# A change to a kernel

A Trainium2 kernel in raw Bass. Each change is traced through the code before it is run; then its result is given, and at the end why.

## The inputs

From the reference program:

~~~python
D_MODEL = 1024
BATCH = 1
SEQ = 1024
DEPTH = 2
DEC_BATCH = 8
DEC_SEQ = 8
PAST_LEN = 2048
PAGE_SIZE = 128
N_EVEN = (DEPTH + 1) // 2
N_ODD = DEPTH // 2
HEAD_DIM = 64
NSA_HEADS = 8
NSA_KV_HEADS = 2
NSA_GROUP = NSA_HEADS // NSA_KV_HEADS
CMP_BLOCK = 64
SEL_BLOCK = CMP_BLOCK
CMP_HIDDEN = 64
SEL_TOPK = 16
NSA_WINDOW = 512
SEL_FORCE = 1.0e4
SSM_HEADS = 8
SSM_HEAD_DIM = 64
SSM_D_INNER = SSM_HEADS * SSM_HEAD_DIM
SSM_GROUPS = 2
SSM_STATE = 128
SSM_CONV = 4
SSM_CHUNK = 128
SSM_CONV_DIM = SSM_D_INNER + 2 * SSM_GROUPS * SSM_STATE
SWA_HEADS = 16
SWA_KV_HEADS = 2
SWA_GROUP = SWA_HEADS // SWA_KV_HEADS
SWA_WINDOW = 128
FFN_HIDDEN = -(-8 * D_MODEL // (3 * 256)) * 256
Q_BLK = 128
RMS_EPS = 1e-6
NSA_WIDTH = NSA_HEADS * HEAD_DIM
NSA_KV_WIDTH = 2 * NSA_KV_HEADS * HEAD_DIM
EVEN_SPLITS = (NSA_WIDTH, NSA_KV_WIDTH, NSA_KV_WIDTH, NSA_KV_WIDTH, 3 * NSA_HEADS, SSM_D_INNER, SSM_CONV_DIM, SSM_HEADS)
EVEN_PROJ = sum(EVEN_SPLITS)
F32 = jnp.float32
~~~

The reference program's inputs, by name, type and shape:

~~~text
x_prompt: float32 [1, 1024, 1024]
x_sample: float32 [8, 8, 1024]
cache_nsa_cmp_kv: float32 [1, 160, 128, 2, 2, 64]
cache_nsa_slc_kv: float32 [1, 160, 128, 2, 2, 64]
state_nsa_win_kv: float32 [1, 8, 512, 2, 2, 64]
state_ssm: float32 [1, 8, 8, 64, 128]
state_ssm_conv: float32 [1, 8, 3, 1024]
state_swa_kv: float32 [1, 8, 128, 2, 2, 64]
page_table: int32 [8, 16]
norm_mix: float32 [2, 1024]
norm_ffn: float32 [2, 1024]
norm_final: float32 [1024]
w_in_even: float32 [1, 1024, 2848]
w_out_even: float32 [1, 1024, 1024]
cmp_pe_k: float32 [1, 64, 64]
cmp_w1_k: float32 [1, 64, 64, 64]
cmp_w2_k: float32 [1, 64, 64]
cmp_pe_v: float32 [1, 64, 64]
cmp_w1_v: float32 [1, 64, 64, 64]
cmp_w2_v: float32 [1, 64, 64]
ssm_conv_w: float32 [1, 4, 1024]
ssm_conv_b: float32 [1, 1024]
ssm_dt_bias: float32 [1, 8]
ssm_a_log: float32 [1, 8]
ssm_d: float32 [1, 8]
ssm_norm: float32 [1, 512]
w_in_odd: float32 [1, 1024, 1280]
w_out_odd: float32 [1, 1024, 1024]
swa_sinks: float32 [1, 16]
w_gate_up: float32 [2, 1024, 5632]
w_down: float32 [2, 2816, 1024]
~~~

## The kernel

This version passes the check below. Parts that the changes do not touch are left out, as marked.

~~~python
from contextlib import ExitStack
import numpy as np
import concourse.bass as bass
from concourse import mybir
F32 = mybir.dt.float32
F32R = mybir.dt.float32r
I32 = mybir.dt.int32
ALU = mybir.AluOpType
ACT = mybir.ActivationFunctionType
AX_X = mybir.AxisListType.X
P = 128
HALF = 64
# ... lines 13 to 20 left out
NT = PT + 1
PAST = 2048
PAGE = 128
NPAGE = PAST // PAGE
# ... lines 25 to 31 left out
PCB = SEQ // BLK
# ... lines 33 to 68 left out
STAGES = ["mix", "dense"]
END = {name: 4 * (n + 1) for n, name in enumerate(STAGES)}
def slopes(n):
    return 2.0 ** (-8.0 * np.arange(1, n + 1) / n)
def constants():
# ... lines 74 to 76 left out
    c["ident"] = np.eye(P)
# ... lines 78 to 99 left out
    bp = np.arange(NB // 2)
# ... lines 101 to 142 left out
        self.engine, self.sem, self.n = engine, sem, 0
# ... lines 144 to 147 left out
def build(nc, d, const):
    ctx = ExitStack()
    with ctx:
# ... lines 151 to 153 left out
        def sem(name):
            if name not in sems:
                sems[name] = ctx.enter_context(nc.semaphore(name))
            return sems[name]
# ... lines 158 to 187 left out
        kvt = at(kv2, NT, 512)
# ... lines 189 to 203 left out
        ident = sb("ident", [P, P])
# ... lines 205 to 225 left out
        ps = ctx.enter_context(nc.psum_tensor("ps", [P, 8, 512], F32))
# ... lines 227 to 264 left out
        dense = []
# ... lines 266 to 282 left out
        def ffn_panels(l):
            for kind, f, e in FSTEPS:
                if kind == "up":
                    dense.append(lambda w, k=f: [(w[:, :, s * P:(s + 1) * P],
# ... lines 287 to 289 left out
                for c in range(0, D_MODEL, n):
                    dense.append(lambda w, f=f, e=e, c=c, n=n: [
                        (w.rearrange("p a b -> p (a b)").rearrange("p (k n) -> p k n", n=n), w_dn[l][:, f:e, c:c + n])])
        for m in range(4):
            dense.append(out_panel0(m))
        ffn_panels(0)
        dense.append(query_panel(w_in1, R1, 0))
        dense.append(lambda w: [(w[:, :, :], w_in1[:, :, 1024:1280])])
        for rp in range(1, 4):
            dense.append(query_panel(w_in1, R1, rp))
        DENSE0 = len(dense)
        for m in range(4):
            dense.append(out_panel1(m))
        ffn_panels(1)
        w_kv0 = at(w0 - 256, KC, WCOL + 32)
        def totals(pieces, slots):
            total, out = [0] * slots, []
            for n, p in enumerate(pieces):
# ... lines 308 to 310 left out
        w_count, wd_count = totals(panels, SLOTS), totals(dense, WSLOTS)
        wd_ready = [sem(f"wd_ready{k}") for k in range(WSLOTS)]
        dense_done = []
        class Engine:
            def __init__(self, e, ns, chain):
                self.e, self.ns, self.stage, self.panel, self.seen = e, ns, 0, 0, [0, 0]
                self.dense = 0
                self.chain = Chain(e, sem(f"chain_{chain}")) if chain else None
                self.count = {}
# ... lines 320 to 324 left out
            def after(self, name, n=1):
                v = self.count.get(name, 0)
                self.count[name] = v + n
# ... lines 328 to 374 left out
        kcp, vcp = cst[:, 480:480 + PCB], cst[:, 496:624]
# ... lines 376 to 390 left out
        loads = {
# ... lines 392 to 399 left out
            "ident_in": [(ident[:], const["ident"])],
# ... lines 401 to 403 left out
            "pe_in": [(xg[0][b * BLK:(b + 1) * BLK, 1 + PT, kv * P + g * HD:kv * P + (g + 1) * HD], d[n][0])
                      for kv, n in enumerate(("cmp_pe_k", "cmp_pe_v")) for b in range(2) for g in range(G)],
# ... lines 406 to 413 left out
        def load(e, name, after=None):
# ... lines 415 to 426 left out
        def tile_n(i):
            return P if i < PT else TS
        def toks(i):
            return slice(i * P, i * P + tile_n(i))
        rs_flat = rstd[:].rearrange("p a b -> p (a b)")[:, 0:T]
        PIECES = [("kv", m, i) for m in range(3) for i in range(NT)]
# ... lines 433 to 437 left out
        def by_act(p):
            kind, _, i = PIECES[p]
# ... lines 440 to 454 left out
        class Pieces:
            def __init__(self, pe, E):
                self.pe, self.E, self.n = pe, E, 0
            def __call__(self, count=1):
                for _ in range(count):
                    self.one()
            def one(self):
# ... lines 462 to 470 left out
                for k in range(KC):
                    if kind == "kv":
                        n = WCOL if u else WCOL + 32
                        mm = nc.tensor.matmul(out[0:tile_n(i), 0:n], hT[:, k, toks(i)], self.w[:, k, 0:n],
# ... lines 475 to 482 left out
        class Evict:
            def __init__(self, e, act):
                self.e, self.act, self.n = e, act, 0
            def __call__(self, count=1):
                for _ in range(count):
                    p, (kind, u, i) = self.n, PIECES[self.n]
                    self.n += 1
                    if by_act(p) != self.act:
                        continue
                    self.e.wait_ge(sem("piece"), p + 1)
                    done = sem("piece_out_act" if self.act else "piece_out_dve")
                    copy = nc.scalar.copy if self.act else nc.vector.tensor_copy
                    src = ps[:, piece_bank(p)]
                    if kind in "xqz":
                        a, b = SPLIT[i]
                        src = src[:, 0:b - a]
                    if kind == "kv":
                        n = tile_n(i)
                        dst = kvt[0:n, i, (u - 1) * 256:u * 256] if u else cmp_raw[:, i] if i < PT else cmp_new
                        if u == 0:
                            copy(gd[0:n, i], src[0:n, WCOL:WCOL + 32])
                        copy(dst, src[0:n, 0:WCOL]).then_inc(done, 1)
                    elif kind == "q":
                        nc.scalar.mul(qT[:, u, a:b], src, HD ** -0.5).then_inc(done, 1)
                    elif kind == "z":
                        copy(zT[:, u, a:b], src).then_inc(done, 1)
                    elif b > SEQ:
                        copy(xbc[:, u, XPAD + a:XPAD + SEQ], src[:, 0:SEQ - a])
# ... lines 511 to 516 stand in the diff
            def raw_pe(i):
                n = tile_n(i)
                x_loaded(pe, i)
                if i:
                    pe.wait_ge(sem("x_raw"), i)
                for c in range(KC):
                    mm = nc.tensor.transpose(ps[:, 2 + c // 4, (c % 4) * n:(c % 4 + 1) * n],
                                             xin[i][0:n, c * P:(c + 1) * P], ident[0:n, 0:n])
                mm.then_inc(sem("raw_tr"), 1)
            def normed_pe(i):
                n = tile_n(i)
                pe.wait_ge(sem("x_normed"), i + 1)
                if i:
                    pe.wait_ge(sem("h_tile"), i)
                for c in range(KC):
                    mm = nc.tensor.transpose(ps[:, c // 4, (c % 4) * n:(c % 4 + 1) * n],
                                             xn[i % 2][0:n, c * P:(c + 1) * P], ident[0:n, 0:n])
                mm.then_inc(sem("normed_tr"), 1)
            for step in range(NT + 2):
                if step == 1:
                    normed_pe(0)
                if step < NT:
                    raw_pe(step)
                if 2 <= step <= NT:
                    normed_pe(step - 1)
                if step == 1:
                    loaded(pe, "setup_in")
                    step_wait(pe, "dve", "ones")
                    nc.tensor.transpose(ps[:, 6, 0:84], rows84, ident[0:84, 0:84])
# ... lines 546 to 559 left out
            for c in range(XC):
                nc.tensor.transpose(ps[:, 2, c * 24:(c + 1) * 24], conv_in[:, c * P:(c + 1) * P], ident[0:24, 0:24])
# ... lines 562 to 582 left out
            for c in range(XC):
                mm = nc.tensor.transpose(ps[0:27, 4 + c // 4, (c % 4) * P:(c % 4 + 1) * P], conv_pack[:, c], ident[:])
# ... lines 585 to 617 left out
        def values_pe(pe, batch):
            first, last = BATCH[batch]
            step_wait(pe, "dve", f"keys{batch}")
            for s in range((last - first) // NPAGE):
                mm = nc.tensor.transpose(ps[0:NCB, 2 + s // 4, (s % 4) * P:(s % 4 + 1) * P],
                                         vcT[batch][:, s * NCB:(s + 1) * NCB], ident[:])
            mm.then_inc(sem("front_pe"), 1)
        def front_dve(dve, E):
# ... lines 626 to 644 left out
            for step in range(NT + 2):
                if step < NT:
                    i, n = step, tile_n(step)
# ... lines 648 to 655 left out
                if 1 <= step <= NT:
                    i, n = step - 1, tile_n(step - 1)
# ... lines 658 to 730 left out
        def keys_dve(dve, E, batch):
# ... lines 732 to 737 left out
            if batch == 0:
                v.tensor_copy(kcp.rearrange("p (n b) -> p n b", b=2), got[:, 0, 1:1 + PT])
                for b in range(2):
                    v.tensor_copy(vcp.rearrange("p (h n b) -> p h n b", h=8, b=2)[:, :, :, b],
# ... lines 742 to 745 left out
        def values_dve(dve, E, batch):
            s0, s1 = BATCH[batch][0] // NPAGE, BATCH[batch][1] // NPAGE
            step_wait(dve, "pe", f"values{batch}")
            for k, s in enumerate(range(s0, s1, 4)):
# ... lines 750 to 752 left out
        def front_act(act, E):
# ... lines 754 to 758 left out
            def root(i):
                n = tile_n(i)
# ... lines 761 to 765 left out
            for step in range(NT + 2):
                if step < NT:
                    i, n = step, tile_n(step)
# ... lines 769 to 833 left out
        def front_pool(pool, E):
# ... lines 835 to 860 left out
            store(pool, rows(d["slc_prompt"][0, 0]).rearrange("(i p) n -> p i n", p=P), kvt[:, 0:PT, 0:256])
            store(pool, d["slc_sample"][0].rearrange("b t a g e -> (b t) (a g e)"), kvt[0:TS, PT, 0:256])
            store(pool, rows(d["win_prompt"][0, 0]).rearrange("(i p) n -> p i n", p=P), kvt[:, 4:PT, 256:512])
            for b in range(NB):
                store(pool, rows(d["win_sample"][0, b])[WIN0 - DL:], kvt[b * DL:(b + 1) * DL, PT, 256:512])
# ... lines 866 to 880 left out
        def w1_load(e, q):
            n = q % W1_CHUNKS * EQ
            for kv, w in enumerate(("cmp_w1_k", "cmp_w1_v")):
# ... lines 884 to 890 left out
        def page_loads(e, pool_view, slot, first, count, semaphore):
            pages = [e.value_load(table[0:1, first + i:first + i + 1], min_val=0, max_val=159) for i in range(count)]
            for i, page in enumerate(pages):
# ... lines 894 to 896 left out
        def numbered_pages(e, batch, first, numbers):
            for p, page in enumerate(numbers, first):
# ... lines 899 to 907 left out
        def front_sp(sp, weights):
            load(sp, "ident_in")
            for i in range(NT):
                src = d["x_prompt"][0, i * P:(i + 1) * P] if i < PT else d["x_sample"].rearrange("b t n -> (b t) n")
                sp.dma_start(xin[i][0:tile_n(i)], src).then_inc(sem(f"x_in{(i + 1) // 2}"), 16)
# ... lines 913 to 938 left out
        def ssm_pe(pe, E, piece):
            def before(c):
                n, t, k = tile_n(c), toks(c), order_of(c)
# ... lines 942 to 944 left out
                for j in range(4):
                    nc.tensor.transpose(ps[0:n, 0, j * P:(j + 1) * P], xc[:, j, t], ident[:])
                for g in range(G):
                    nc.tensor.transpose(ps[0:n, 1, g * P:(g + 1) * P], xc[:, 4 + g, t], ident[:])
# ... lines 949 to 969 left out
            for b in range(NB + 1):
                if b < NB:
                    for j in range(4):
                        mm = nc.tensor.transpose(ps[:, 4 * (1 - b % 2), j * P:(j + 1) * P], s0_in[:, b, j], ident[:])
# ... lines 974 to 993 left out
                if j in (1, 3):
                    piece()
            pe.wait_ge(sem("s_new"), 4)
            before(0)
            for c in range(PT):
                n, s = P, (c + 1) % 2
                if c == 0:
                    piece(1)
                if c + 1 < PT:
                    before(c + 1)
                if c == 1:
                    scores_pe(pe)
                piece(SSM_PIECES[c] - (c == 0))
                pe.wait_ge(sem("ssm_ops"), c + 2)
                if c:
                    pe.wait_ge(sem("ssm_post_out"), c)
                for g in range(G):
                    nc.tensor.matmul(ps[:, 4, g * 256:(g + 1) * 256], m_bt[s][0:n, g], m_xw[s][0:n, 4 * g:4 * g + 4],
                                     start=True, stop=True)
                for h in range(SH):
                    out = ps[h % 2 * HD:(h % 2 + 1) * HD, 5, h // 2 * P:h // 2 * P + n]
                    if c:
# ... lines 1016 to 1021 stand in the diff
            mm.then_inc(sem("front_pe"), 1)
        def scores_pe(pe):
            for p in range(FIRST["z"] - 2, FIRST["z"]):
                piece_evicted(pe, p)
            for i in range(PT):
                for r in range(R0):
                    for g in range(G):
                        o = (i * R0 + r) * PCB
                        half = slice(g * HD, (g + 1) * HD)
                        mm = nc.tensor.matmul(ps[:, 6 + g, o:o + PCB], qT[half, r, toks(i)], kcp[half], start=True, stop=True)
            mm.then_inc(sem("front_pe"), 1)
            step_wait(pe, "dve", "kc_added")
        def ssm_dve(dve, E):
            v, ch = nc.vector, E.chain
            def operands(c):
                n, t, k = tile_n(c), toks(c), order_of(c)
                s = k % 2
                dve.wait_ge(sem("ssm_pre"), k + 1)
                if k >= 3:
                    dve.wait_ge(sem("ssm_post_out"), k - 2)
                v.tensor_tensor(m_xdt[s][0:n], ps[0:n, 0].rearrange("p (h e) -> p h e", h=SH),
                                dtok[0:n, c, 0:8].unsqueeze(2).to_broadcast([n, SH, HD]), ALU.mult)
# ... lines 1044 to 1069 left out
            def output(c):
                n, t = tile_n(c), toks(c)
# ... lines 1072 to 1138 left out
        def ssm_act(act, E, evict):
            def operands(c):
                n, k = tile_n(c), order_of(c)
# ... lines 1142 to 1201 left out
        UNITS = [(r, i, br) for r in range(R0) for i in range(PT) for br in range(2)]
        VA = HD + 2
        def v_of(br, i, g):
            c = 256 * br + P + g * HD
            return kvt[:, i, c:c + HD]
        def key_tiles(u):
            _, i, br = UNITS[u]
# ... lines 1209 to 1213 left out
            edges = [n * c // k for c in range(k + 1)]
            return list(zip(edges, edges[1:]))
        first_chunk = [0]
        for u in range(len(UNITS)):
            first_chunk.append(first_chunk[-1] + len(chunks(u)))
        def scores(u, g):
            n = key_tiles(u)[1]
            b = 2 * g + (UNITS[u][2] if n <= 4 else 0)
            return ps[:, b:b + 2 if n > 4 else b + 1].rearrange("p b c -> p (b c)")[:, 0:n * P]
        def attn_pool(pool, E):
            pool.wait_ge(stored, 16 * stores[0])
            pool.wait_ge(sem("kt_s"), 1)
            for b in range(2):
                window_load(pool, b)
            for ri in range(len(UNITS) // 2):
                r, i, _ = UNITS[2 * ri]
                o = oN[:, r, toks(i)]
                pool.wait_ge(sem("at_o"), ri + 1)
                E.chain(nc.gpsimd.tensor_tensor(ob[ri % 2][:, 0], ob[ri % 2][:, 0], ob[ri % 2][:, 1], ALU.add))
                pool.wait_ge(sem("at_base"), ri + 1)
                nc.gpsimd.tensor_tensor(o, o, ob[ri % 2][:, 0], ALU.add).then_inc(sem("at_oT"), 1)
        def window_load(e, b):
# ... lines 1236 to 1253 stand in the diff
            mm.then_inc(sem("front_pe"), 1)
            pe.wait_ge(sem("kt_s"), 1)
            pe.wait_ge(sem("kt_w"), 1)
            n_units = len(UNITS)
            def score(u):
                r, i, br = UNITS[u]
                j0, n = key_tiles(u)
                big = n > 4 or u > 0 and key_tiles(u - 1)[1] > 4
                if u >= (1 if big else 2):
                    pe.wait_ge(sem("at_scored"), 2 * u if big else 2 * u - 2)
                for a in range(0, n * P, 512):
                    b = min(a + 512, n * P)
                    for g in range(G):
                        half = slice(g * HD, (g + 1) * HD)
                        mm = nc.tensor.matmul(scores(u, g)[:, a:b], qT[half, r, toks(i)],
                                              (kS, kW)[br][half, j0 * P + a:j0 * P + b], start=True, stop=True)
                mm.then_inc(sem("at_qk"), 1)
            def turn(u, c):
                k = first_chunk[u] + c
                j, e = chunks(u)[c]
                for g in range(G):
                    if c == 0:
# ... lines 1276 to 1278 left out
                    for b in range(j, e):
                        mm = nc.tensor.transpose(ps[:, 4 + g, (b - j) * P:(b - j + 1) * P],
                                                 sp3[u % 3][:, g, b * P:(b + 1) * P], ident[:])
                    mm.then_inc(sem(f"at_tr{g}"), 1)
            def compressed(ri):
                r, i, _ = UNITS[2 * ri]
# ... lines 1285 to 1303 left out
            def factors(ri):
                pe.wait_ge(sem("at_s"), ri + 1)
                for br in range(2):
                    for g in range(G):
                        k = 4 * (ri % 2) + 2 * br + g
                        mm = nc.tensor.matmul(ps[g * HD:(g + 1) * HD, 6 + ri % 2, (2 + br) * P:(3 + br) * P],
                                              scal[:, k:k + 1].to_broadcast([P, HD]), ident[:], start=True, stop=True)
# ... lines 1311 to 1329 left out
            for k, (a, b) in enumerate(SPLIT):
# ... lines 1331 to 1340 left out
        def attn_dve(dve, E):
            v, ch = nc.vector, E.chain
            dve.wait_ge(sem("kt_tr"), 1)
# ... lines 1344 to 1352 left out
            def score(u, g):
                _, i, br = UNITS[u]
# ... lines 1355 to 1363 left out
            def factor_rows(ri):
                r, i, _ = UNITS[2 * ri]
# ... lines 1366 to 1416 left out
        def attn_act(act, E):
            act.wait_ge(sem("kt_tr"), 2)
# ... lines 1419 to 1429 left out
            def base(ri):
                r, i, _ = UNITS[2 * ri]
# ... lines 1432 to 1456 left out
        ROW_AT = (23040, 38424, 16896, 17920, 40056)
        WKEYS_AT = ((0, 0), (1, 0), (2, 0), (3, 0), (4, 0), (0, 0), (3, 0), (1, 1))
        WVALS_AT = ((0, 1), (1, 1), (2, 1), (3, 1), (4, 1), (1, 0), (2, 0), (0, 1))
# ... lines 1460 to 1464 left out
        win_k, win_v, _ = halves(ROW_AT, WKEYS_AT, WVALS_AT, 4)
# ... lines 1466 to 1494 left out
        NEW_S = kvt[0:TS, PT, 0:256]
        NEW_W = kvt[0:TS, PT, 256:512]
# ... lines 1497 to 1499 left out
        dgroups = key_groups(0, [0])
        for p in range(NPAIR):
            dgroups += key_groups(p, range(1, 5))
            if p == 0:
                dgroups += key_groups(1, [0])
            else:
                if p >= 2:
                    dgroups.append(("o", p - 2, 0))
                dgroups += [("p", p - 1, j) for j in range(6)]
                if p + 1 < NPAIR:
                    dgroups += key_groups(p + 1, [0])
        dgroups += [("o", 2, 0)] + [("p", NPAIR - 1, j) for j in range(6)] + [("o", 3, 0)]
        def turned(e, b):
            e.wait_ge(sem("dt_tr"), dgroups.index(("k", b, 4)) + 1)
        def copied_by(kind, j):
            return "dve" if kind == "p" and j % 2 == 0 else "act"
        def group_copied(e, k):
            name = copied_by(dgroups[k][0], dgroups[k][2])
            e.wait_ge(sem(f"dt_cp_{name}"), sum(copied_by(o[0], o[2]) == name for o in dgroups[:k + 1]))
# ... lines 1519 to 1540 left out
        def page_numbers(e, kind, b):
            _, pages = nc.values_load_multi_w_load_instructions(table[0:1, b * NPAGE:(b + 1) * NPAGE], [kind],
# ... lines 1543 to 1546 left out
        def dec_pages(e, b, pages):
            for j, page in enumerate(pages):
                e.dma_start(both_halves(page_at[b], j), page_of(slc_halves, page)).then_inc(seq_in(b), 16)
        def dec_pool(pool, E):
# ... lines 1551 to 1561 left out
            pool.wait_ge(sem("dt_cp_dve"), sum(copied_by(o[0], o[2]) == "dve" for o in dgroups))
        def dec_pe(pe, E):
# ... lines 1564 to 1575 left out
            def group(kind, b, j):
                k = done[0]
                assert dgroups[k] == (kind, b, j)
                done[0] += 1
                if k >= 2:
                    group_copied(pe, k - 2)
                return ps[:, 6 + k % 2]
            def turn_keys(b, j):
                if j == 0:
                    pe.wait_ge(seq_in(b), 16 * NPAGE * (1 if b == NB - 1 else 1 + SEQ_SLOT[:b].count(SEQ_SLOT[b])))
                if j == 4:
                    pe.wait_ge(sem(f"win_in{SEQ_SLOT[b]}"), 32 * (1 + SEQ_SLOT[:b].count(SEQ_SLOT[b])))
                bank = group("k", b, j)
                for i in range(4):
                    src = page_k[b][:, 4 * j + i] if j < 4 else win_k[b][:, i]
                    mm = nc.tensor.transpose(bank[:, i * P:(i + 1) * P], src, ident[:])
# ... lines 1592 to 1595 left out
            def score_pair(p, j):
                pair = [(b, slice(b % 2 * HD, (b % 2 + 1) * HD)) for b in (2 * p, 2 * p + 1)]
                group_copied(pe, dgroups.index(("k", 2 * p + 1, j)))
# ... lines 1599 to 1608 left out
            def values(bp):
                pe.wait_ge(sem("dt_e"), bp + 1)
                for j in range(6):
                    bank = group("p", bp, j)
                    if j < 5:
                        for i in range(4):
                            src = ds[:, 8 * j + 2 * i:8 * j + 2 * i + 2].rearrange("p a b -> p (a b)") if j < 4 \
                                else dw[:, i * P:(i + 1) * P]
                            mm = nc.tensor.transpose(bank[:, i * P:(i + 1) * P], src, ident[:])
                    else:
                        nc.tensor.transpose(bank[0:TS, 0:P], ds[:, NCB], ident[:])
                        nc.tensor.transpose(bank[0:TS, P:2 * P], dw[:, WIN0:], ident[:])
                        mm = nc.tensor.transpose(bank[0:NCB, 2 * P:3 * P], pc[:, bp], ident[:])
                    mm.then_inc(sem("dt_tr"), 1)
                if bp + 1 < NB // 2:
                    pe.wait_ge(sem("dt_read"), 2 * bp + 3)
                if bp:
                    pe.wait_ge(sem("dt_ob"), bp)
                for k in (done[0] - 2, done[0] - 1):
                    group_copied(pe, k)
                pair = [(b, slice(b % 2 * HD, (b % 2 + 1) * HD)) for b in (2 * bp, 2 * bp + 1)]
                selected, window, compressed = (slice(k * P, (k + 1) * P) for k in (1, 2, 3))
                for j in range(NPAGE):
                    for b, c in pair:
                        nc.tensor.matmul(ps[c, 5, selected], pts[:, j, c], page_v[b][:, j], start=j == 0, stop=False)
                for b, c in pair:
                    nc.tensor.matmul(ps[c, 5, selected], ptx[:, 0, c], NEW_S[:, P:], start=False, stop=True)
                if bp + 2 < NPAIR:
                    turn_pair(bp + 2, 0)
                for j in range(4):
                    for b, c in pair:
                        nc.tensor.matmul(ps[c, 5, window], pts[:, NPAGE + j, c], win_v[b][:, j], start=j == 0, stop=False)
                for b, c in pair:
                    nc.tensor.matmul(ps[c, 5, window], ptx[:, 1, c], NEW_W[:, P:], start=False, stop=True)
                for b, c in pair:
# ... lines 1644 to 1651 stand in the diff
                for j in range(5):
                    if j < 4:
                        turn_pair(p, j + 1)
                    elif p == 0:
                        turn_pair(1, 0)
                    if p == 0 and j == 0:
                        pe.wait_ge(sem("dt_dve"), 2)
                    if p == 0 and j == 2:
                        pe.wait_ge(sem("dt_dve"), 1)
                    if p == 0 and j == 4:
                        pe.wait_ge(sem("dt_dve"), 4)
                    if p == 1 and j in (0, 4):
                        pe.wait_ge(sem("dt_read"), 1 + j // 4)
                    if p >= 2 and j == 0:
                        pe.wait_ge(sem("dt_read"), 2 * p)
                    if p >= 2 and j == 4:
                        pe.wait_ge(sem("dt_ob"), p - 1)
                    score_pair(p, j)
                    if p == 0 and j == 0:
                        pe.wait_ge(sem("dt_dve"), 3)
                        for bp in range(NPAIR):
                            mm = nc.tensor.matmul(ps[:, 5, 256:256 + NCB], pair_sum[:, 96 - 32 * bp:224 - 32 * bp], pc[:, bp],
                                                  start=bp == 0, stop=bp == NPAIR - 1)
                        mm.then_inc(sem("dt_c"), 1)
                    if p == 0 and j == 3:
                        pe.wait_ge(sem("dt_dve"), 5)
                        nc.tensor.matmul(ps[:, 5, 384:512], pair_back, sel_bd.rearrange("p b n -> p (b n)"), start=True, stop=True)\
                            .then_inc(sem("dt_c"), 1)
                if p >= 2:
                    turn_out(p - 2)
                if p:
                    values(p - 1)
# ... lines 1684 to 1689 stand in the diff
                act.wait_ge(sem("dt_tr"), k + 1)
                if p:
                    act.wait_ge(sem("dt_qk"), 5 * (p - 1) + j + 1)
                nc.scalar.copy(kt[b % 2][:, 4 * j:4 * j + 4], ps[:, 6 + k % 2].rearrange("p (a b) -> p a b", a=4))\
                    .then_inc(sem("dt_cp_act"), 1)
        def copy_probs(e, copy, which, bp):
            for j in range(6):
                if copied_by("p", j) != which:
                    continue
                k = dgroups.index(("p", bp, j))
                e.wait_ge(sem("dt_tr"), k + 1)
                if bp:
                    e.wait_ge(sem("dt_pv"), bp)
                b4 = ps[:, 6 + k % 2].rearrange("p (a b) -> p a b", a=4)
                if j < 5:
                    i = copy(pts[:, 4 * j:4 * j + 4], b4)
                else:
                    copy(ptx[:, 0:2], b4[0:TS, 0:2])
                    i = copy(ptx[0:NCB, 2], b4[0:NCB, 2])
                i.then_inc(sem(f"dt_cp_{which}"), 1)
        def dec_act(act, E):
            DS_PART = ((0, 16), (16, NCB + 1))
            def exp_selected(bp, k):
# ... lines 1713 to 1755 left out
        def copy_out(act, bp):
            k = dgroups.index(("o", bp, 0))
# ... lines 1758 to 1766 left out
        def dec_dve(dve, E):
# ... lines 1768 to 1770 left out
            for k, (a, b) in enumerate(SPLIT):
# ... lines 1772 to 1819 left out
            for bp in range(NB // 2):
# ... lines 1821 to 1829 left out
                if bp:
                    dve.wait_ge(sem("dt_tr"), dgroups.index(("p", bp - 1, 5)) + 1)
# ... lines 1832 to 1875 left out
        def split_weights(pool, E, count):
            for _ in range(count):
                n = E.dense
                E.dense += 1
                s = n % WSLOTS
                last = n == len(dense) - 1
                if last:
                    pool.wait_ge(sem("w_end"), 16)
                else:
                    pool.wait_ge(wd_ready[s], wd_count[n])
                raw, lo = w_raw[s], w_lo[s]
                if last:
                    raw, lo = w_raw_end, w_lo_end
                    pool.wait_ge(*dense_done[n - WSLOTS])
                E.chain(nc.gpsimd.tensor_copy(w_hi[s], raw))
                nc.gpsimd.tensor_tensor(lo, raw, w_hi[s].bitcast(F32), ALU.subtract).then_inc(w_split, 1)
        def split_panel(pe, E, cols):
            n = E.dense
            E.dense += 1
            pe.wait_ge(w_split, n + 1)
            lo = w_lo[n % WSLOTS] if n < len(dense) - 1 else w_lo_end
# ... lines 1897 to 1899 left out
        def split_unit(pe, E, s, n, w_of, x_of, before=None):
            E.unit_start(s)
            order = [(kind, k) for k in range(n) for kind in ("hh", "hl", "lh")]
            for m, (kind, k) in enumerate(order):
# ... lines 1904 to 1907 left out
                for j, (a, b) in enumerate(SPLIT):
                    mm = nc.tensor.matmul(ps[:, 3 * s + j, 0:b - a], w, x[:, a:b], start=m == 0, stop=m == len(order) - 1)
            mm.then_inc(unit_ready[s], 1)
        def lead_pair(pe, E, w_of, x_of, before, between=None):
            parts = [[(kind, k) for k in range(KC) for kind in ("hh", "lh")], [("hl", k) for k in range(KC)]]
            for part, order in enumerate(parts):
                for s in range(2):
                    if part == 0:
                        E.unit_start(s)
                    for m, (kind, k) in enumerate(order):
# ... lines 1918 to 1921 left out
                        for j, (a, b) in enumerate(SPLIT):
# ... lines 1923 to 1928 left out
        def lead_down(pe, E, n, w_of, x_of, made):
            early = max(n - 2, 1)
            for s, chunks in ((0, range(n - 1)), (1, range(early)), (0, (n - 1,)), (1, range(early, n))):
                if 0 in chunks:
                    E.unit_start(s)
                for k in chunks:
                    made(k)
                    (wh, wl), (xh, xl) = w_of(s, k), x_of(k)
                    for m, (w, x) in enumerate(((wh, xh), (wh, xl), (wl, xh))):
                        for j, (a, b) in enumerate(SPLIT):
# ... lines 1939 to 1952 left out
        def sums_pe(pe, E):
            pe.wait_ge(sem("acc_done"), E.after("acc_done") + 1)
# ... lines 1955 to 1957 left out
        def late_sums_pe(pe, E, tokens=False):
# ... lines 1959 to 1963 left out
        def token_sums_pe(pe, E):
            for i in range(NT):
                mm = nc.tensor.matmul(ps[0:tile_n(i), 7, i:i + 1], acc_sq[:, toks(i)], ones[:, 0:1], start=True, stop=True)
            mm.then_inc(sem("token_sums"), 1)
        def sums_act(act, E):
# ... lines 1969 to 1972 left out
            act.wait_ge(sem("sums"), E.count["sums"])
# ... lines 1974 to 1990 left out
        def residual_dve(dve, E, g0=None, split=True, at_once=False, back=False):
            v = nc.vector
            def add_square(u):
# ... lines 1994 to 1998 left out
                if u == KC - 1:
                    dve.sem_inc(sem("acc_done"), 1)
# ... lines 2001 to 2004 left out
            for u in range(KC):
                E.unit_wait(u % 2)
                if back and u in [a for a, _ in X_BACK]:
                    dve.wait_ge(sem("x_back"), 16 * ([a for a, _ in X_BACK].index(u) + 1))
                for j, (a, b) in enumerate(SPLIT):
# ... lines 2010 to 2049 left out
        def ffn_pe(pe, E, final=False):
# ... lines 2051 to 2084 left out
        def ffn_act(act, E):
            sums_act(act, E)
            for kind, k, _ in FSTEPS:
# ... lines 2088 to 2092 left out
        def ffn_dve(dve, E, g0, split):
            v = nc.vector
            for kind, k, e in FSTEPS:
                if kind == "up":
# ... lines 2097 to 2100 left out
                    for j, (p, q) in enumerate(SPLIT):
# ... lines 2102 to 2107 left out
                    for j, (p, q) in enumerate(SPLIT):
# ... lines 2109 to 2121 left out
        def proj1_pe(pe, E):
            first = parts_ready(pe, E, "h_hi", "h_lo")
            for kind, r in Q_UNITS:
# ... lines 2125 to 2140 left out
                for i in range(NT):
                    s, t, n = i % 2, toks(i), tile_n(i)
                    E.unit_start(s)
                    for k in range(KC):
                        for m, (x, w) in enumerate(((h_hi, hi), (h_lo, hi), (h_hi, lo))):
# ... lines 2146 to 2149 left out
        def keys1_pe(pe, tiles):
            for i in tiles:
                n = tile_n(i)
                mm = nc.tensor.transpose(ps[:, 6 + i // 4 % 2, (i % 4) * P:(i % 4) * P + n], kvt1[0:n, i, 0:P], ident[0:n, 0:n])
            mm.then_inc(sem("kt1_tr"), 1)
        def proj1_act(act, E):
# ... lines 2156 to 2158 left out
            for i in range(0, NT, 2):
                E.unit_wait(0)
                n = tile_n(i)
# ... lines 2162 to 2167 left out
        def proj1_dve(dve, E):
# ... lines 2169 to 2171 left out
            for kind, r in Q_UNITS:
                if kind == "q":
                    for s in range(2):
                        E.unit_wait(s)
                        for j, (a, b) in enumerate(SPLIT):
# ... lines 2177 to 2206 left out
        POS = {kind: n for n, (kind, _) in enumerate(items) if kind != "unit"}
# ... lines 2208 to 2218 left out
        def swa_pe(pe, E):
# ... lines 2220 to 2222 left out
            for n in range(N1 + 4):
# ... lines 2224 to 2241 left out
                if u is not None:
                    r, i2 = U1[u]
                    after_attn(pe, "exp", u + 1)
                    for ii in range(2):
                        if u:
                            pe.wait_ge(sem(f"sw_copied{ii}"), u)
                        for k in range(4):
# ... lines 2249 to 2251 left out
                            mm = nc.tensor.transpose(ps[:, 4 + ii, k * P:(k + 1) * P],
                                                     s1[u % 3][:, 2 * ii + g, j * P:(j + 1) * P], ident[:])
                        mm.then_inc(sem("sw_tr"), 1)
                u = unit_at(n - 3)
                if u is not None:
# ... lines 2257 to 2271 left out
                    for ii in range(2):
                        for g in range(G):
                            k = 2 * ii + g
                            mm = nc.tensor.matmul(ps[g * HD:(g + 1) * HD, 6 + u % 2, (2 + ii) * P:(3 + ii) * P],
                                                  den6[u % 6][:, k:k + 1].to_broadcast([P, HD]), ident[:], start=True, stop=True)
                    mm.then_inc(sem("at_ot"), 1)
        def sample_pe(pe, kind, to8, bank):
# ... lines 2279 to 2287 left out
            for b in range(NB):
                if kind == "turn":
                    mm = nc.tensor.transpose(to8[:, b], raw1[:, b, 0:P], ident[:])
                elif kind == "old":
                    mm = nc.tensor.matmul(to8[:, b], qbd1[:, b], kb1[:, b], start=True, stop=True)
                elif kind == "new":
                    mm = nc.tensor.matmul(bank[:, b * TS:(b + 1) * TS], qbd1[:, b], kT1[:, SEQ:], start=True, stop=True)
                elif kind == "probs":
                    mm = nc.tensor.transpose(to8[:, b], sd1[:, b, 0:P], ident[:])
                elif kind == "probs_new":
                    mm = nc.tensor.transpose(to8[0:TS, b], sd1[:, b, P:], ident[:])
# ... lines 2299 to 2360 left out
        def sample_dve(dve, E, kind, from8, bank):
# ... lines 2362 to 2367 left out
            elif kind == "new":
                i = v.tensor_tensor(sd1[:, :, P:], bank.rearrange("p (b t) -> p b t", b=NB), new1, ALU.add)
# ... lines 2370 to 2415 left out
                                                 bias=neg1[u % 3][:, k:k + 1], accum_out=den6[u % 6][:, k:k + 1])
                    i.then_inc(sem("at_exp"), 1)
            act.wait_ge(sem("sw_scored"), N1)
            after_attn(act, "o", len(U1))
        def swa_pool(pool, E):
            pool.wait_ge(sem("kt1"), 2)
            store(pool, rows(d["swa_prompt"][0, 0]), kvt1[:, PT - 1])
            for b in range(NB):
                store(pool, rows(d["swa_sample"][0, b])[WIN1 - DL:], kvt1[b * DL:(b + 1) * DL, PT])
            after_attn(pool, "qk", 1)
            E.chain(nc.gpsimd.memset(qbd1, 0.0))
            for g in range(G):
                half = slice(g * HD, (g + 1) * HD)
                i = nc.gpsimd.tensor_copy(qbd1[half, :, g * HD:(g + 1) * HD].rearrange("p b (r t) -> p b r t", r=R1),
                                          qT1[half, :, SEQ:].rearrange("p r (b t) -> p b r t", b=NB))
            i.then_inc(sem("sd_pool"), 1)
            pool.wait_ge(sem("sd_dve"), 1)
            for b in range(0, NB, 2):
                i = nc.gpsimd.tensor_tensor(sd1[:, b:b + 2], sd1[:, b:b + 2],
                                            small[:, 48 + b:50 + b].unsqueeze(2).to_broadcast([P, 2, WIN1 + TS]), ALU.subtract)
            i.then_inc(sem("sd_pool"), 1)
            pool.wait_ge(sem("sd_dve"), 2)
            for b in range(0, NB, 2):
# ... lines 2439 to 2444 stand in the diff
            for r in range(OUT_FIRST[1]):
                after_attn(pool, "o", (r + 1) * (PT // 2))
                nc.gpsimd.tensor_copy(o_hi[1][r], oT1[:, r]).then_inc(sem("o_hi"), 1)
                pool.wait_ge(sem("o_hi"), KC + r + 1)
                for a, b in O_PARTS:
                    i = nc.gpsimd.tensor_tensor(o_lo[1][r][:, a:b], oT1[:, r, a:b], o_hi[1][r][:, a:b].bitcast(F32), ALU.subtract)
                i.then_inc(sem("o_lo"), 1)
        FIN = ((0, 3 * P), (3 * P, 6 * P), (6 * P, T))
        FIN_BANKS = ((4, 5), (6, 3))
        OUT_AFTER = (3, 5, 7)
        sq2 = [blocks[:, 3 * P * k:3 * P * (k + 1)] for k in range(2)]
        yo = [at(c0 + k * D_MODEL, D_MODEL, 1)[:, :, 0] for k in range(NT)]
        def fin_tiles(j):
            return range(3 * j, 3 * j + 3)
        def fin_roots(j):
            return [(P, slice(3 * j, min(3 * j + 3, PT)))] + ([(TS, slice(PT, NT))] if j == 2 else [])
# ... lines 2461 to 2469 stand in the diff
            def turn_out(i):
                n = tile_n(i)
                pe.wait_ge(sem("hg"), KC * (i // 3 + 1))
                if i >= 2:
                    pe.wait_ge(sem("y_half0"), i - 1)
                    pe.wait_ge(sem("y_half1"), i - 1)
                for c in range(KC):
                    mm = nc.tensor.transpose(ps[0:n, FIN_BANKS[i % 2][c // 4], (c % 4) * P:(c % 4 + 1) * P],
                                             spot_b[c][:, toks(i)], ident[:])
                mm.then_inc(sem("y_tr"), 1)
            def final_chunk(j, u, k):
                a, b = FIN[j]
                (wh, wl), (xh, xl) = w_of(u, k), x_of(k)
                for m, (w, x) in enumerate(((wh, xh), (wh, xl), (wl, xh))):
                    mm = nc.tensor.matmul(ps[:, (KC * j + u) % 3, 0:b - a], w, x[:, a:b], start=k == 0 and m == 0,
                                          stop=k == n - 1 and m == 2)
                return mm
            for s in range(2):
                pe.wait_ge(unit_free[s], E.seen[s])
            for j in range(len(FIN)):
                for u in range(KC):
                    if j or u >= 3:
                        pe.wait_ge(sem("fin_free"), KC * j + u - 2)
                    for k in range(n if j or u >= 3 else 0):
# ... lines 2494 to 2499 stand in the diff
                    if j == 0 and u < 3:
                        mm = final_chunk(0, u, n - 1)
                    mm.then_inc(sem("fin"), 1)
                    if j and u == 1:
                        sums(j - 1)
                    if j and u + 1 in OUT_AFTER:
                        turn_out(fin_tiles(j - 1)[OUT_AFTER.index(u + 1)])
            sums(2)
            for i in fin_tiles(2):
                turn_out(i)
        def copy_tile(e, scaled, which, i):
            n = tile_n(i)
            e.wait_ge(sem("rtok_done"), 2 + i // 3)
            e.wait_ge(sem("y_tr"), i + 1)
            scaled(yo[i][0:n, which * 512:(which + 1) * 512], ps[0:n, FIN_BANKS[i % 2][which]], rtok[0:n, i:i + 1])\
                .then_inc(sem(f"y_half{which}"), 1)
        def final_dve(dve, E):
            v = nc.vector
            sq0 = E.after("x_sq", KC * len(FIN))
            def scaled(o, i, r):
                return v.tensor_scalar(o, i, r, None, ALU.mult)
            def add_square(j, u):
                a, b = FIN[j]
                dve.wait_ge(sem("x_sq"), sq0 + KC * j + u + 1)
                if u:
                    v.tensor_tensor(acc_sq[:, a:b], acc_sq[:, a:b], sq2[u % 2][:, 0:b - a], ALU.add).then_inc(sem("acc_added"), 1)
                    dve.wait_ge(sem("acc_added"), 3 * (KC - 2) + (KC - 1) * j + u)
                if u == KC - 1:
                    dve.sem_inc(sem("acc_done"), 1)
            def roots(j):
                dve.wait_ge(sem("fin_root"), j + 1)
                for n, c in fin_roots(j):
                    i = v.reciprocal(rtok[0:n, c], rtok[0:n, c])
                i.then_inc(sem("rtok_done"), 1)
            for j, (a, b) in enumerate(FIN):
# ... lines 2535 to 2548 left out
        def final_act(act, E):
# ... lines 2550 to 2559 left out
            for j, (a, b) in enumerate(FIN):
# ... lines 2561 to 2575 left out
        def store_sp(sp):
            for i in range(NT):
# ... lines 2578 to 2580 left out
                sp.dma_start(dst, yo[i][0:tile_n(i)]).then_inc(sem("y_stored"), 16)
# ... lines 2582 to 2587 left out
        def _(pe):
# ... lines 2589 to 2599 left out
            E.end_stage("dense")
        @block.scalar
        def _(act):
# ... lines 2603 to 2618 left out
            E.end_stage("dense")
        @block.vector
        def _(dve):
            E = Engine(dve, nc.vector, "dve")
            front_dve(dve, E)
            attn_dve(dve, E)
            dec_dve(dve, E)
            E.end_stage("mix")
            out_dve(dve, E, 0)
            residual_dve(dve, E, gain("ffn", 0), back=True)
            ffn_dve(dve, E, ffn_gain(0), split=True)
            proj1_dve(dve, E)
            swa_dve(dve, E)
            out_dve(dve, E, 1)
            residual_dve(dve, E, gain("ffn", 1))
            ffn_dve(dve, E, ffn_gain(1), split=False)
            E.end_stage("dense")
        @block.gpsimd
        def _(pool):
            E = Engine(pool, nc.gpsimd, "pool")
            front_pool(pool, E)
            attn_pool(pool, E)
            dec_pool(pool, E)
            split_weights(pool, E, 1)
# ... lines 2643 to 2649 stand in the diff
        def _(sp):
            sent = [0]
            def weights(upto):
                while sent[0] < upto:
                    n = sent[0]
                    if n >= SLOTS:
                        sp.wait_ge(*panel_done[n - SLOTS])
                    for dst, src in panels[n](wp[n % SLOTS] if n else w_kv0):
                        sp.dma_start(dst, src).then_inc(w_ready[n % SLOTS], 16)
                    sent[0] += 1
            dense_sent = [0]
            def dense_weights(upto):
                while dense_sent[0] < upto:
                    n = dense_sent[0]
                    last = n == len(dense) - 1
                    if n >= WSLOTS:
                        sp.wait_ge(*dense_done[n - WSLOTS - last])
                    w = (w_raw_end if last else w_raw[n % WSLOTS]).rearrange("p (a b) -> p a b", a=KC)
                    for dst, src in dense[n](w):
                        sp.dma_start(dst, src).then_inc(sem("w_end") if last else wd_ready[n % WSLOTS], 16)
                    dense_sent[0] += 1
            front_sp(sp, weights)
            dec_sp(sp)
# ... lines 2673 to 2675 left out
            for k, (a, b) in enumerate(X_BACK):
# ... lines 2677 to 2680 left out
            dense_weights(DENSE0 - 3)
            sp.wait_ge(sem("token_sums"), 1)
            load(sp, "bias1_in")
            dense_weights(DENSE0 + 1)
            sp.wait_ge(*dense_done[DENSE0 - 1])
            load(sp, "raw1_in")
            sp.wait_ge(sem("sw_scored"), POS["values"] + 1)
            dense_weights(len(dense))
# ... lines 2689 to 2693 left out
def kernel(**inputs):
# ... lines 2695 to 2710 left out
    return tuple(got[f"out_{name}"] for name, _ in OUTPUTS)
~~~

## The check

Each version is built for the chip and then run in the instruction-level simulator with its race detector on. The run must end, and the outputs must be finite and agree with the reference within bounds. A version can fail by a data race, a semaphore race, a deadlock, NaN or inf, wrong values, a read of memory that it has not written, or a refusal by the build. The simulator fills memory that was never written with NaN and refuses most reads of bytes that still belong to an earlier tile. The race detector takes semaphore waits and drains, with what follows from them, as order. Queue order serves between TensorE's matmuls and transposes, except in the row-tile case below; on another engine it does not order a compute instruction's write after an earlier compute instruction's read, whatever the distance. It also counts as data races, when nothing orders them, two engines on one PSUM bank and 32-partition quadrant, reads included; two matmuls from different row tiles of one tiling mode into one bank and quadrant; and two Pool instructions in which different Q7 cores both read or both write the same 16 partitions, the cores being counted from each operand's start partition. A wait on an engine's compute instruction covers its earlier compute instructions. Most reads of SBUF or PSUM bytes last written under another tensor's name are refused, padding included.

## Change 1, to the kernel above

~~~diff
--- before.py
+++ after.py
@@ -511,6 +511,9 @@
                         copy(tail[:, u, :, XPAD:], src[:, SEQ - a:].rearrange("p (b t) -> p b t", b=NB)).then_inc(done, 1)
                     else:
                         copy(xbc[:, u, XPAD + a:XPAD + b], src).then_inc(done, 1)
+        def idle_products(out, count):
+            for _ in range(count):
+                nc.tensor.matmul(out, ident[:], ident[:], start=True, stop=True)
         def front_pe(pe, E):
             loaded(pe, "ident_in")
             piece = Pieces(pe, E)
@@ -1016,6 +1019,8 @@
                         nc.tensor.matmul(out, m_st[:, h], m_eac[s][:, h, 0:n], start=True, stop=False)
                     mm = nc.tensor.matmul(out, m_xdt[s][0:n, h], m_seg[s][0:n, h, 0:n], start=c == 0, stop=True)
                 mm.then_inc(sem("ssm_post"), 1)
+            turn_rows_pe(0)
+            idle_products(ps[:, 3, 0:P], 5)
             pe.wait_ge(sem("ssm_post_out"), PT)
             for j in range(4):
                 mm = nc.tensor.transpose(ps[:, 4, j * P:(j + 1) * P], m_st[:, 2 * j:2 * j + 2], ident[:])
@@ -1236,18 +1241,21 @@
             src = d["state_nsa_win_kv"][0, b].rearrange("(j p) a g e -> p j a (g e)", p=P)
             for h, dst in enumerate((win_k[b], win_v[b])):
                 e.dma_start(dst, src[:, :, h]).then_inc(sem(f"win_in{SEQ_SLOT[b]}"), 16)
+        def turn_rows_pe(k):
+            dst0, col = ((0, 0), (3, 256))[k]
+            for i in range(NT):
+                n = tile_n(i)
+                mm = nc.tensor.transpose(ps[:, dst0 + i // 4, (i % 4) * P:(i % 4) * P + n],
+                                         kvt[0:n, i, col:col + P], ident[0:n, 0:n])
+            if k == 0:
+                mm = nc.tensor.transpose(ps[:, 2, 256:384], vcp, ident[:])
+            mm.then_inc(sem("kt_tr"), 1)
         def attn_pe(pe, E):
+            idle_products(ps[:, 3, 0:P], 2)
             step_wait(pe, "dve", "final")
             for p in range(len(PIECES) - 2, len(PIECES)):
                 piece_evicted(pe, p)
-            for k, (dst0, col) in enumerate(((0, 0), (3, 256))):
-                for i in range(NT):
-                    n = tile_n(i)
-                    mm = nc.tensor.transpose(ps[:, dst0 + i // 4, (i % 4) * P:(i % 4) * P + n],
-                                             kvt[0:n, i, col:col + P], ident[0:n, 0:n])
-                    if k == 0 and i == NT - 1:
-                        mm = nc.tensor.transpose(ps[:, 2, 256:384], vcp, ident[:])
-                mm.then_inc(sem("kt_tr"), 1)
+            turn_rows_pe(1)
             step_wait(pe, "dve", "kc_p")
             for i in range(PT):
                 mm = nc.tensor.transpose(ps[:, 6 + i // 4, (i % 4) * P:(i % 4 + 1) * P], sc[:, i], ident[:])
@@ -1644,8 +1652,10 @@
                     mm = nc.tensor.matmul(ps[c, 5, compressed], ptx[0:NCB, 2, c], vc[:, b], start=True, stop=True)
                 mm.then_inc(sem("dt_pv"), 1)
             def turn_out(bp):
+                bank = group("o", bp, 0)
+                if bp >= 2:
+                    idle_products(bank[:, P:2 * P], 4)
                 pe.wait_ge(sem("dt_ob"), bp + 1)
-                bank = group("o", bp, 0)
                 nc.tensor.transpose(bank[:, 0:P], ob_dec[bp % 2], ident[:]).then_inc(sem("dt_tr"), 1)
             turn_pair(0, 0)
             for p in range(NPAIR):
@@ -1684,6 +1694,7 @@
             turn_out(2)
             values(3)
             turn_out(3)
+            idle_products(ps[:, 6 + (len(dgroups) - 2) % 2, 0:P], 11)
         def copy_keys(act, p, j):
             for b in (2 * p, 2 * p + 1):
                 k = dgroups.index(("k", b, j))
@@ -2439,6 +2450,7 @@
                 i = nc.gpsimd.tensor_tensor(sd1[:, b:b + 2], sd1[:, b:b + 2],
                                             small[:, 8 + b:10 + b].unsqueeze(2).to_broadcast([P, 2, WIN1 + TS]), ALU.mult)
             i.then_inc(sem("sd_pool"), 1)
+            split_weights(pool, E, 1)
             pool.wait_ge(sem("sw_scored"), POS["values"] + 1)
             pool.wait_ge(stored, 16 * stores[0])
             O_PARTS = [(a, min(a + 272, T)) for a in range(0, T, 272)]
@@ -2461,9 +2473,11 @@
         def final_pe(pe, E, n, w_of, x_of, made):
             sums0 = E.after("acc_done", len(FIN))
             def sums(j):
-                pe.wait_ge(sem("acc_done"), sums0 + j + 1)
                 if j:
                     pe.wait_ge(sem("rtok_done"), 1 + j)
+                if j == 2:
+                    idle_products(ps[:, 7, 256:384], 9)
+                pe.wait_ge(sem("acc_done"), sums0 + j + 1)
                 for i in fin_tiles(j):
                     mm = nc.tensor.matmul(ps[0:tile_n(i), 7, i:i + 1], acc_sq[:, toks(i)], ones[:, 0:1], start=True, stop=True)
                 mm.then_inc(sem("token_sums"), 1)
@@ -2494,6 +2508,8 @@
                         mm = final_chunk(j, u, k)
                     if j == 0 and u == 0:
                         for k in range(n):
+                            if k == n - 1:
+                                idle_products(ps[:, 3, 0:P], 9)
                             made(k)
                             for v in range(3 if k < n - 1 else 0):
                                 final_chunk(0, v, k)
@@ -2643,7 +2659,7 @@
             E.end_stage("mix")
             split_weights(pool, E, DENSE0 - 1)
             swa_pool(pool, E)
-            split_weights(pool, E, len(dense) - DENSE0)
+            split_weights(pool, E, len(dense) - DENSE0 - 1)
             E.end_stage("dense")
             pool.wait_ge(stored, 16 * stores[0])
         @block.sync
~~~

### Trace

1. Hunks, in order.
- Adds `idle_products(out, count)`: matmuls of `ident` by `ident`, `start=True, stop=True`, no semaphore.
- End of `ssm_pe`: `turn_rows_pe(0)` (PSUM banks 0 to 2; reads `kvt`, `vcp`; increments `kt_tr`) and 5 idle products into bank 3, both before `pe.wait_ge(sem("ssm_post_out"), PT)`.
- `attn_pe`: loop moved into `turn_rows_pe`; 2 idle products into bank 3 before `step_wait(pe, "dve", "final")`; only k = 1 stays.
- `turn_out(bp)` in `dec_pe`: `group` moved above the `dt_ob` wait; 4 idle products into `bank[:, P:2 * P]` for bp >= 2.
- End of `dec_pe`: 11 idle products into bank `6 + (len(dgroups) - 2) % 2`.
- `swa_pool`: one `split_weights` moved before the `sw_scored` and `stored` waits.
- `sums(j)`: waits swapped; 9 idle products into `ps[:, 7, 256:384]` at j = 2.
- `final_pe`: 9 idle products into bank 3 at k = n - 1.
- Pool block: last split count reduced by one.

2. Operands and counts. The idle output is [128, 128] fp32 inside one bank, and `ident` is loaded at `loaded(pe, "ident_in")`. `kt_tr` still gets 1 from k = 0 and 2 from k = 1, in that order, both attached to the last transpose. With PT = 8, NT = 9, k = 0 writes bank 0 (i = 0 to 3), bank 1 (i = 4 to 7), bank 2 columns 0:64 (i = 8) and bank 2 columns 256:384. Legal and unchanged in shape.

3. Banks 0 and 1 under the moved `turn_rows_pe(0)`. `before(c)` writes `ps[0:n, 0, ...]` and `ps[0:n, 1, ...]`, and `ssm_dve.operands` reads `ps[0:n, 0]`. The loop waits `pe.wait_ge(sem("ssm_ops"), c + 2)`: 2 at c = 0, 5 at c = 3, 9 at c = 7. The sample tile runs first, so 9 covers all nine operand rounds. If `ssm_ops` is raised after the last reader, banks 0 and 1 are free. Its increments and the reads by `ssm_act.operands` are left out. `before(c + 1)` reuses the same banks after `ssm_ops` reached c + 1, plus waits in left-out lines 942 to 944, which the moved code does not repeat. Are ScalarE reads of round 9 covered? Not shown.

4. Waits dropped for k = 0. Before the change these transposes stood behind `ssm_post_out >= PT`, `step_wait(pe, "dve", "final")` and `piece_evicted(pe, p)` for the last two pieces. All three now come later. The last trip issues `piece(SSM_PIECES[7])`, whose banks come from `piece_bank(p)`. That function is left out. Printed lines use banks 0, 1, 4 and 5 for the state-space work. `scores_pe` uses banks 6 and 7 after evicting pieces `FIRST["z"] - 2` and `- 1`, and returns only after `kc_added`. This fits two alternating piece banks at 6 and 7, but does not prove it. If so, banks 2 and 3 belong to the unprinted part of `before` (lines 949 to 969), and the late evictions still precede the `sc` transposes into 6 and 7.

5. Bank 2 and bank 3 in that window. Could `output(7)` on VectorE, or ScalarE, still read them? The `ssm_post` matmuls go to banks 4 and 5, and `before(c + 1)` is issued before the products of c with no printed wait on output c. So anything `before` writes must be consumed by the operand round, not by `output`; otherwise the passing loop would overwrite it. That leaves `ssm_ops >= 9` as the cover. The idle products at the head of `attn_pe` fall in the same state of bank 3, and `turn_rows_pe(1)` follows on the same engine.

6. Sources of k = 0. `kvt[0:n, i, 0:128]` is written by the evictions of pieces ("kv", 1, i), early in `PIECES`. These alternate between engines by `by_act`. `scores_pe` waits on two much later pieces at c = 1, and later pieces wait again on bank reuse in left-out lines. A wait covers that engine's earlier copies. `vcp` is written in `keys_dve` batch 0 right after `kcp`; `scores_pe` ends with `step_wait(pe, "dve", "kc_added")`, a later VectorE step than those copies. Both reads are ordered.

7. Consumers of `kt_tr` = 1. `attn_dve` waits for it only after `front_dve` ends in VectorE's program, so its copies into `kS` cannot run earlier than that engine's final step. Formerly it also inherited, through TensorE, the ScalarE evictions of the last two pieces. Now it inherits them only if `front_dve` waits on ScalarE itself. Whether `kS` aliases memory those copies touch is left out. Meanwhile TensorE writes banks 4 and 3 to 5 while VectorE reads 0 to 2, which are distinct banks. `attn_act` waits `kt_tr` 2, unchanged.

8. `turn_out`. For ("o", 2, 0) at index k, `group` waits `group_copied(pe, k - 2)`, whose group used the same bank `6 + k % 2`. The idle write lands after that copy, and before the transpose that raises `dt_tr`; the Trainium skill (TensorE: Matmul & The Clock Gate) states that matmuls start and end in program order. `copy_out` therefore reads after both. Swapping two TensorE waits only changes their order, since both are still needed before the transpose; `dt_ob` comes from other engines that do not need this transpose.

9. End of `dec_pe`. Index len - 1 is ("o", 3, 0) and len - 2 is ("p", 3, 5), in the other bank. `values(3)` ran `for k in (done[0] - 2, done[0] - 1): group_copied(pe, k)`, which covers ("p", 3, 5): j = 5 is odd, so ScalarE copied it and the `dt_cp_act` wait applies. The increment sits on the second copy and covers the first. ScalarE's `copy_out` of the last group reads the other bank. Closed by that wait.

10. Moved split. It handles n = DENSE0 and waits `wd_ready[s]`. SP runs `dense_weights(DENSE0 + 1)` before `load(sp, "raw1_in")`, so the panel is sent before the sample work that raised `sd_dve`. No cycle forms. It overwrites `w_hi[s]` and `w_lo[s]`, last read for panel DENSE0 - WSLOTS; the DMA waited `dense_done[n - WSLOTS]`, so the order passes through `wd_ready`. Totals: 1 + (DENSE0 - 1) + 1 + (len - DENSE0 - 1) = len(dense). What it loses is the `sw_scored`, `stored`, `after_attn` and `o_hi` waits. SP holds only panels above DENSE0 behind `sw_scored`, and the raw slot of panel DENSE0 is already written early. Whether `w_hi[s]` or `w_lo[s]` alias attention buffers is left out.

11. `sums(2)`. Bank 7 was last read for `token_sums` of j = 1. `rtok_done >= 3` follows `roots(1)`, which waited `fin_root` 2 from ScalarE. The idle write comes after that wait and before the increment of `token_sums`. Its `start=True` clears bits only, and each sum is a single start-stop matmul. Ordered on both sides.

12. Bank 3 in `final_pe`. `final_chunk` accumulates in banks `(KC * j + u) % 3`, 0 to 2, so no open group loses its bits. Earlier units used banks `3 * s + j`; bank 3 is slot 1, and `pe.wait_ge(unit_free[s], E.seen[s])` runs for both slots first. `FIN_BANKS` reuses bank 3 only later, in `turn_out(1)`. The `unit_free` wait settles it.

13. Weighing. No printed line shows a fault on any schedule. The riskiest access is `turn_rows_pe(0)` with the bank 3 idle products at the end of `ssm_pe`, closed as far as the printed code goes by `pe.wait_ge(sem("ssm_ops"), c + 2)` at c = 7. The open points are the unprinted readers of banks 0 to 3, `piece_bank`, and aliasing of `kS` or under the early split; any of these could appear as a data race. The forecast is a pass, with moderate confidence.

Verdict before the run: it passes the check (chance of passing: 57 in 100).

### Result

The version passed the check. It also gave the right result on a Trainium2 chip.

## Why change 1 passed

A near version failed with a data race:

~~~text
PsumBankConflict: PSUM bank conflict (core 0): DVE READ(ps) and the earlier PE WRITE(ps) both use PSUM bank 2, partitions 0-31, and nothing orders them: the earlier instruction is PE instruction #1787 and engine DVE is only synchronized with PE instructions through #1785.
Prior Instruction I-2039 :  PE Matmult out=[dt.float32@ps_set+1408:[[4096, 128], [1, 128]]] in=[dt.float32@ident_set:[[128, 128], [1, 128]], dt.float32@ident_set:[[128, 128], [1, 128]]] start_tensor_calc=True stop_tensor_calc=True tile_size=(128, 128) tile_position=(0, 0) 
[cut]
~~~

From that version to this one:

~~~diff
--- before.py
+++ after.py
@@ -1021,5 +1021,5 @@
                 mm.then_inc(sem("ssm_post"), 1)
             turn_rows_pe(0)
-            idle_products(ps[:, 2, 384:512], 5)
+            idle_products(ps[:, 3, 0:P], 5)
             pe.wait_ge(sem("ssm_post_out"), PT)
             for j in range(4):
@@ -1252,5 +1252,5 @@
             mm.then_inc(sem("kt_tr"), 1)
         def attn_pe(pe, E):
-            idle_products(ps[:, 2, 384:512], 2)
+            idle_products(ps[:, 3, 0:P], 2)
             step_wait(pe, "dve", "final")
             for p in range(len(PIECES) - 2, len(PIECES)):
@@ -1695,5 +1695,5 @@
             values(3)
             turn_out(3)
-            idle_products(ps[:, 6 + (len(dgroups) - 1) % 2, P:2 * P], 11)
+            idle_products(ps[:, 6 + (len(dgroups) - 2) % 2, 0:P], 11)
         def copy_keys(act, p, j):
             for b in (2 * p, 2 * p + 1):
@@ -2474,7 +2474,9 @@
             sums0 = E.after("acc_done", len(FIN))
             def sums(j):
-                pe.wait_ge(sem("acc_done"), sums0 + j + 1)
                 if j:
                     pe.wait_ge(sem("rtok_done"), 1 + j)
+                if j == 2:
+                    idle_products(ps[:, 7, 256:384], 9)
+                pe.wait_ge(sem("acc_done"), sums0 + j + 1)
                 for i in fin_tiles(j):
                     mm = nc.tensor.matmul(ps[0:tile_n(i), 7, i:i + 1], acc_sq[:, toks(i)], ones[:, 0:1], start=True, stop=True)
@@ -2519,5 +2521,4 @@
                     if j and u + 1 in OUT_AFTER:
                         turn_out(fin_tiles(j - 1)[OUT_AFTER.index(u + 1)])
-            idle_products(ps[:, 7, 256:384], 9)
             sums(2)
             for i in fin_tiles(2):
~~~

The tightest place is the window after `turn_rows_pe(0)` raises `kt_tr` to 1. Once `front_dve` has ended too, `attn_dve` may read the transposed rows, and bank 2 holds two of them: tile 8 in columns 0:64 and `vcp` in 256:384. The idle products carry no semaphore, so unless VectorE has waited on a later TensorE instruction, only their bank keeps them clear of that read.

The rule comes from the Trainium skill (PSUM — Partial Sum Buffer): two engines on one bank and quadrant collide even on disjoint columns, and on trn2 this raises an error. The check counts it as a data race.

The near version wrote `idle_products(ps[:, 2, 384:512], ...)`. The message's offset fits: 2 × 512 + 384 = 1408. `turn_rows_pe(0)` does not write these columns, but the bank is the one VectorE reads. The write is #1787, and VectorE is synchronized only through #1785. It is likely the second of the two products at the head of `attn_pe`, with #1785 the transpose that raises `front_pe`. The message does not separate this site from the five products in `ssm_pe`.

This version writes `ps[:, 3, 0:P]` at both sites. Bank 3 is next filled by `turn_rows_pe(1)` on the same engine. Its likely reader is `attn_act`, behind `act.wait_ge(sem("kt_tr"), 2)`, an increment on a later TensorE instruction that covers the idle products.

The trace in hindsight. Step 7 decided it: TensorE writes banks 3 to 5 while VectorE reads 0 to 2. It did not name the idle products there. Step 13 ranked the earlier readers, closed by `ssm_ops`, as riskiest; the near version failed on the later reader of bank 2.

Steps 3 to 7 and 10 rested on left-out lines or inference: the `ssm_ops` increments, `piece_bank`, the banks of `before`, the place of `kc_added`, VectorE's reads after `kt_tr`, and aliasing of `kS`, `w_hi` and `w_lo`. The pass shows that none of these races in the check. It does not show which banks the pieces use. The message confirms that VectorE reads bank 2.

To carry over. When a matmul without a semaphore is added as filler, check its PSUM bank and quadrant, not its columns, against earlier readers and against readers already released by a preceding increment. Row tiles apart, it is safe in columns that hold nothing still to be read, in a bank that holds no open accumulation, whose earlier readers and writers on other engines TensorE has already waited for, and whose next reader or writer on another engine waits on a later TensorE matmul or transpose.
